# A change to a kernel

A Trainium2 kernel in raw Bass. Each change is traced through the code before it is run; then its result is given, and at the end why.

## The inputs

From the reference program:

~~~python
D_MODEL = 1024
BATCH = 1
SEQ = 512
DEPTH = 2
N_MIXERS = 2
N_RET_LAYERS = (DEPTH + 1) // 2
N_DSA_LAYERS = DEPTH // 2
D_FF = 2816
RMS_EPS = 1e-6
RET_HEADS = 4
RET_DK = D_MODEL // RET_HEADS
RET_DV = 2 * RET_DK
RET_CHUNK = 128
ROT_BASE = 10000.0
RET_IN = 2 * RET_HEADS * RET_DK + 2 * RET_HEADS * RET_DV
DSA_HEADS = 8
DSA_HEAD_DIM = D_MODEL // DSA_HEADS
DSA_Q_RANK = 256
DSA_KV_RANK = 256
IDX_HEADS = 8
IDX_DIM = 64
TOPK_MAX = 256
Q_BLOCK = 128
DSA_IN = DSA_Q_RANK + DSA_KV_RANK + IDX_DIM + IDX_HEADS
kernel_name = 'hybrid_retention_dsa_macaron'
_drawn_inputs = setup_inputs
def setup_inputs(seed: int = 0) -> dict:
    key = jax.random.key(seed)
    ks = iter(jax.random.split(key, 32))
    def w(shape, fan_in):
        return jax.random.normal(next(ks), shape, jnp.float32) * (fan_in ** -0.5)
    def gain(shape):
        return 1.0 + 0.02 * jax.random.normal(next(ks), shape, jnp.float32)
    NR, ND = N_RET_LAYERS, N_DSA_LAYERS
    return {
        'x': jax.random.normal(next(ks), (BATCH, SEQ, D_MODEL), jnp.float32),
        'norm_ffn1': gain((DEPTH, D_MODEL)),
        'w_ffn1_in': w((DEPTH, D_MODEL, 2 * D_FF), D_MODEL),
        'w_ffn1_out': w((DEPTH, D_FF, D_MODEL), D_FF),
        'norm_mix': gain((DEPTH, D_MODEL)),
        'norm_ffn2': gain((DEPTH, D_MODEL)),
        'w_ffn2_in': w((DEPTH, D_MODEL, 2 * D_FF), D_MODEL),
        'w_ffn2_out': w((DEPTH, D_FF, D_MODEL), D_FF),
        'ret_w_in': w((NR, D_MODEL, RET_IN), D_MODEL),
        'ret_w_out': w((NR, RET_HEADS * RET_DV, D_MODEL), RET_HEADS * RET_DV),
        'dsa_w_in': w((ND, D_MODEL, DSA_IN), D_MODEL),
        'dsa_q_norm': gain((ND, DSA_Q_RANK)),
        'dsa_kv_norm': gain((ND, DSA_KV_RANK)),
        'dsa_w_uq': w((ND, DSA_Q_RANK, DSA_HEADS * DSA_HEAD_DIM), DSA_Q_RANK),
        'dsa_w_qidx': w((ND, DSA_Q_RANK, IDX_HEADS * IDX_DIM), DSA_Q_RANK),
        'dsa_kidx_g': gain((ND, IDX_DIM)),
        'dsa_kidx_b': 0.02 * jax.random.normal(next(ks), (ND, IDX_DIM), jnp.float32),
        'dsa_w_uk': w((ND, DSA_KV_RANK, DSA_HEADS, DSA_HEAD_DIM), DSA_KV_RANK),
        'dsa_w_uv': w((ND, DSA_KV_RANK, DSA_HEADS, DSA_HEAD_DIM), DSA_KV_RANK),
        'dsa_w_out': w((ND, DSA_HEADS * DSA_HEAD_DIM, D_MODEL), DSA_HEADS * DSA_HEAD_DIM),
        'final_norm': gain((D_MODEL,)),
    }
def setup_inputs(seed=0):
    import zlib
    import numpy as np
    out = dict(_drawn_inputs(seed))
    spreads = {}
    factors = {'norm_ffn1': 3.043,
     'norm_ffn2': 4.071,
     'dsa_q_norm': 5.059,
     'dsa_kv_norm': 8.0,
     'dsa_kidx_g': 5.427,
     'dsa_kidx_b': 5.04,
     'final_norm': 2.95}
    for name, (base, spread) in spreads.items():
        noise = np.random.default_rng([zlib.crc32(name.encode()), seed]).standard_normal(out[name].shape)
        drawn = base * np.exp(spread * noise) if base else spread * noise
        out[name] = __import__('jax').numpy.asarray(drawn.astype(out[name].dtype))
    for name, factor in factors.items():
        out[name] = (out[name] * factor).astype(out[name].dtype)
    return out
~~~

## The kernel

This version passes the check below. Parts that the changes do not touch are left out, as marked.

~~~python
from contextlib import ExitStack
import numpy as np
import concourse.bass as bass
from concourse import mybir
P = 128
D_MODEL, SEQ, D_FF = 1024, 512, 2816
EPS = 1e-6
CHUNKS = D_MODEL // P
BLOCKS = SEQ // P
FF_TILES = D_FF // P
RET_HEADS, RET_DK, RET_DV = 4, 256, 512
ROT_BASE = 10000.0
RET_TILES = RET_HEADS * RET_DV // P
V_TILES = RET_DV // P
HEADS, HEAD_DIM = 8, 128
# ... lines 16 to 20 left out
UNSELECTED = -1.0e37
UNIT = 2048
# ... lines 23 to 39 left out
HALF_CHUNKS, HALF_SEQ = CHUNKS // 2, SEQ // 2
# ... lines 41 to 50 left out
OUT_SLOTS = 4
# ... lines 52 to 88 left out
    through = RET_LOADS[n][:RET_LOADS[n].index(key) + 1]
# ... lines 90 to 101 left out
def build(nc, ctx, x_in, w_ffn_in, w_ffn_out, w_ret_in, w_ret_out, w_dsa, w_dsa_idx,
# ... lines 103 to 105 left out
    def at(name, offset, width, dtype=FP32):
        return nc.alloc_sbuf_tensor_at(name, [P, width], dtype, offset=offset)
# ... lines 108 to 130 left out
    SUM = HALF_CHUNKS * HALF_SEQ
# ... lines 132 to 148 left out
    ones = at("ones", post + 16384 + chunk + 4 * P, P)
# ... lines 150 to 165 left out
    sum_part = at("sum_part", gated_at + 12 * chunk, HALF_CHUNKS * HALF_SEQ)
# ... lines 167 to 172 left out
    top = gated_at
    def place(name, width, dtype=FP32):
        nonlocal top
        t = at(name, top, width, dtype)
        top += (4 * width + 31) // 32 * 32
# ... lines 178 to 181 left out
    temp_at = top
# ... lines 183 to 185 left out
    scores_at = top
# ... lines 187 to 192 left out
    scores_hi = at("scores_hi", top, from_key[BLOCKS], FP32R)
    ret_r_norm = at("ret_r_norm", top, SEQ)
    assert top + 4 * from_key[BLOCKS] <= room
# ... lines 196 to 201 left out
    top = arena = gated_at + 2 * 4 * UNIT
    q_heads = place("q_heads", HEADS * SEQ)
    o_hi = nc.alloc_sbuf_tensor_at("o_hi", [P, HEADS * SEQ], FP32R, offset=arena)
    k_heads = place("k_heads", HEADS * SEQ)
    v_at = top
# ... lines 207 to 209 left out
    uq_hi = nc.alloc_sbuf_tensor_at("uq_hi", [P, UNIT], FP32R, offset=v_at - 16384)
    uq_lo = nc.alloc_sbuf_tensor_at("uq_lo", [P, UNIT], FP32R, offset=v_at - 8192)
    uq_raw = nc.alloc_sbuf_tensor_at("uq_raw", [P, UNIT], FP32, offset=v_at - 24576)
# ... lines 213 to 218 stand in the diff
    select_bias = place("select_bias", to_query[BLOCKS])
    probs_at = top
    probs_t = [place(f"probs_t{n}", SEQ) for n in range(3)]
# ... lines 222 to 229 left out
    minus_max = place("minus_max", 4)
    row_sum = place("row_sum", 4)
    row_inv = place("row_inv", 4)
    dsa_temp = place("dsa_temp", 4 * SEQ)
# ... lines 234 to 239 stand in the diff
    assert top <= post + 16384
    squares_at = {"ffn": at("ffn_square", post + 3 * chunk, SEQ),
                  "ret": ret_square, "dsa": dsa_square}
    bank = [ctx.enter_context(nc.psum_tensor(f"bank{n}", [P, SEQ], FP32)) for n in range(8)]
    def sem(name):
        return ctx.enter_context(nc.semaphore(name))
# ... lines 246 to 285 left out
        sem("latent_hi_made"), sem("latent_lo_made"), sem("k_idx_made"))
    q_idx_done, q_idx_hi_made, q_idx_lo_made = sem("q_idx_done"), sem("q_idx_hi_made"), sem("q_idx_lo_made")
    k_zeroed, k_idx_hi_made, k_idx_lo_made = sem("k_zeroed"), sem("k_idx_hi_made"), sem("k_idx_lo_made")
    dots_done, relu_done = sem("dots_done"), sem("relu_done")
# ... lines 290 to 295 stand in the diff
        sem("logits_done"), sem("max_done"), sem("exp_done"), sem("probs_done"))
    idx_copied, idx_turned = sem("idx_copied"), sem("idx_turned")
    probs_turned, probs_t_copied = sem("probs_turned"), sem("probs_t_copied")
    early_out_done, early_updated = sem("early_out_done"), sem("early_updated")
    o_done, o_hi_made, o_lo_made = sem("o_done"), sem("o_hi_made"), sem("o_lo_made")
# ... lines 301 to 322 left out
    DSA_BLOCKS = range(TOP_K // P, BLOCKS)
    DOTS = [(b, hh) for b in DSA_BLOCKS for hh in range(IDX_HEADS)]
    DOT_BANKS = (4, 5, 6, 7)
# ... lines 326 to 331 stand in the diff
    EARLY_OUT = 17
    RESULT_AT = [4 * q + (4 if 4 * q + 5 == EARLY_OUT else 5) for q in range(len(STEPS) // 4 - 1)]
    POOL_SPLITS = (DSA_UNITS - DSA_OUT_UNITS - 2, DSA_UNITS)
# ... lines 335 to 350 left out
    def tile(t, i):
        return t[:, i * P:(i + 1) * P]
# ... lines 353 to 383 left out
        before = sum(UNITS_OF[k] for k in SUBLAYERS[:s] if k != "ffn")
# ... lines 385 to 419 left out
    def ret_source(kind, h, i):
# ... lines 421 to 424 left out
        elif kind == "o":
            n, i = (((0, 3), (0, 3), (0, 1), (2, 3))[h][i // 2]), i % 2
        elif h == 0:
# ... lines 428 to 457 left out
    def step_bufs(i):
        keys = P * (STEPS[i][0] + 1)
        return (keys, bank[(2, 0, 1)[i % 3]][:, :keys], cols(dsa_temp, i % 4)[:, :keys],
                bank[3 + i % 2][:, :keys], probs_t[i % 3][:, :keys], slice(i % 4, i % 4 + 1))
    def four_heads(t, q):
        part = t[:, :].rearrange("p (h t) -> p h t", h=HEADS)
# ... lines 464 to 469 stand in the diff
        return bank[d % 2][:, :HALF_SEQ]
    @block.sync
    def _(sp):
# ... lines 473 to 493 left out
        for s, kind in enumerate(SUBLAYERS):
            u0, g0 = FIRST_UNIT[s], groups_before(s)
            if kind == "ffn":
# ... lines 497 to 500 left out
                elif SUBLAYERS[s - 1] == "ffn":
                    sp.wait_ge(unit_done, u0 - 1)
                elif SUBLAYERS[s - 1] == "ret":
                    sp.wait_ge(ret_part_used, ret_product(RET_HEADS - 1, "S4w22"))
                else:
                    sp.wait_ge(o_lo_made, len(STEPS) // 4)
# ... lines 507 to 516 left out
                elif s > 0:
# ... lines 518 to 533 left out
                for n in range(FFN_OUT_UNITS):
                    if n == 0:
                        sp.wait_ge(part_used, parts_through(f, GROUPS - 1, PRODUCTS.index("S2T2")))
                    elif n == 1:
                        sp.wait_ge(part_used, parts_through(f, GROUPS - 1, PRODUCTS.index("S3T3")))
                    elif n == 2:
                        sp.wait_ge(part_used, parts_through(f, GROUPS - 1, PRODUCTS.index("x22T4")))
                    elif n == 3:
# ... lines 542 to 547 left out
            elif kind == "ret":
# ... lines 549 to 576 left out
                for h in range(RET_HEADS):
# ... lines 578 to 581 left out
                    elif after < RET_HEADS:
# ... lines 583 to 598 left out
                    elif after < RET_HEADS:
# ... lines 600 to 636 left out
    def _(pool):
        nc.gpsimd.memset(minus_half[:, :], -0.5).then_inc(consts_made, 1)
        nc.gpsimd.memset(ones[:, :], 1.0).then_inc(consts_made, 1)
# ... lines 640 to 661 left out
        for s, kind in enumerate(SUBLAYERS):
# ... lines 663 to 669 left out
            if kind == "dsa":
# ... lines 671 to 723 left out
                    if n == 1:
                        split_unit(u0 + 7)
                split_unit(u0 + 8)
# ... lines 727 to 733 stand in the diff
                        n = i - EARLY_OUT - 1
                        split_half(u0 + DSA_UNITS - 2 + n // 2, n % 2)
            if kind == "ffn":
# ... lines 737 to 740 left out
    def _(act):
        copy = ACT.Copy
        def split_unit(u, pair=0):
# ... lines 744 to 751 left out
            elif n >= 2 and SUBLAYERS[stage_of(u)] != "ffn":
                act.wait_ge(unit_done, u - 1 + 2 * pair)
            nc.scalar.activation(hi[:, :size], raw[:, :size], copy).then_inc(w_hi_made, 1)
        def split_part(f, h, source, ready=None):
# ... lines 756 to 759 left out
            nc.scalar.activation(in_four(part_hi[part_slot(h)]), source, copy).then_inc(part_hi_made, 1)
# ... lines 761 to 765 left out
        def split_ret(kind, h, i):
            n = ret_part(kind, h, i)
            source, of = ret_source(kind, h, i)
            if 2 <= n < 6:
                act.wait_ge(unit_done, FIRST_UNIT[SUBLAYERS.index("ret")] - (1 if n < 4 else 0))
            elif n >= 6:
                act.wait_ge(ret_part_used, n - 3)
            if of is None:
                act.wait_ge(first_loaded["qk".index(kind)], 16)
            elif kind == "g" and "T" in PRODUCTS[i // 2]:
                before = 2 * ("S1T1", "S2T2", "S3T3", "x22T4").index(PRODUCTS[i // 2])
                act.wait_ge(sums_made, 8 * (g0 + h) + before + i % 2 + 1)
            else:
                act.wait_ge(ret_quad_loaded[of], ret_load_count(of, (kind, h)))
            nc.scalar.activation(ret_part_bufs(kind, h, i)[0], source, copy).then_inc(ret_hi_made, 1)
        def stream_hi(norm, k):
            nc.scalar.activation(cols(xn_hi, k), cols(x_res, k), copy, scale=gain(norm, k))\
                .then_inc(xn_hi_made, 1)
        def copy_broadcast(which, to):
            act.wait_ge(broadcast_done, broadcast_count(which))
            nc.scalar.activation(to[:, :], bank[STAT_BANK][:, :], copy).then_inc(r_ready, 1)
# ... lines 787 to 789 left out
        def scaled_copy(s, k):
            nc.scalar.activation(cols(ret_sum_part, k, HALF_SEQ), cols(x_res, HALF_CHUNKS + k)[:, HALF_SEQ:],
                                 copy, scale=gain(s, HALF_CHUNKS + k)).then_inc(x22_scaled, 1)
# ... lines 793 to 805 left out
        for s, kind in enumerate(SUBLAYERS):
# ... lines 807 to 809 left out
            if kind == "ffn":
# ... lines 811 to 816 left out
                for k in range(HALF_CHUNKS):
                    nc.scalar.activation(cols(sum_part, k, HALF_SEQ), cols(x_res, HALF_CHUNKS + k)[:, HALF_SEQ:],
                                         copy, scale=gain(s, HALF_CHUNKS + k)).then_inc(x22_scaled, 1)
# ... lines 820 to 826 left out
                def sum_hi(n):
                    nc.scalar.activation(s_hi[n][:, :], s_raw[n][:, :], copy).then_inc(s_hi_made, 1)
# ... lines 829 to 840 left out
                def copy_product(g, i, to, copied):
                    act.wait_ge(part_used, parts_through(f, g, i))
                    for t in range(2):
                        nc.scalar.activation(to[t][:, :], bank[(0, 4)[i] + t][:, :], copy).then_inc(copied, 1)
                def store_turned(g, half):
                    for n in range(2):
# ... lines 847 to 849 left out
                        nc.scalar.activation(to[:, first:first + 2, HALF_SEQ * half:HALF_SEQ * (half + 1)],
                                             bank[6 + n][:, :].rearrange("p (n t) -> p n t", n=2), copy)\
                            .then_inc(gated_stored, 1)
                def store_rest():
                    for n in range(2):
                        act.wait_ge(gated_turned, turned0 + n + 1)
                        nc.scalar.activation(cols(gated_raw, REST[n]), bank[6 + n][:, :], copy)\
                            .then_inc(gated_stored, 1)
                def rest_gate():
                    act.wait_ge(part_used, parts_through(f, 0, -1))
                    act.wait_ge(r_col_done, stat_count(("norm", s)))
                    for t in range(BLOCKS):
                        both = bank[(6, 7, 2, 3)[t]][:, :].rearrange("p (n a c) -> p n a c", n=2, a=2)
                        nc.scalar.activation(rest_of(t), both[:, :, 0, :], ACT.Silu, scale=r_col[:, t:t + 1])\
                            .then_inc(rest_gate_made, 1)
                def gate_1(g):
                    for t in range(2):
                        act.wait_ge(gate1_summed, 2 * (g0 + g) + t + 1)
                        nc.scalar.activation(p1[t][:, :], p1[t][:, :], ACT.Silu, scale=r_col[:, t:t + 1])\
                            .then_inc(gate1_made, 1)
                def gate_2(g):
                    for t in range(2):
                        act.wait_ge(gate2_summed, 2 * (g0 + g) + t + 1)
                        nc.scalar.activation(u2[t][:, :], u2[t][:, :], ACT.Silu, scale=r_col[:, 2 + t:3 + t])\
                            .then_inc(gate2_made, 1)
                def gated_hi_of(order):
                    for n in GATED_ORDER[order]:
                        if n < 8:
                            act.wait_ge(part_used, parts_through(f, GROUPS - 1, PRODUCTS.index("S4w22")))
                        elif n < 12:
# ... lines 880 to 885 left out
                        nc.scalar.activation(gated_hi[n][:, :], cols(gated_raw, n), copy)\
                            .then_inc(gated_hi_made, 1)
                def s3_hi():
                    act.wait_ge(s_made, 13 * m + 13)
                    for k in range(HALF_CHUNKS):
                        nc.scalar.activation(cols(s_hi[2], k, HALF_SEQ), cols(s_raw[2], k, HALF_SEQ), copy,
                                             scale=gain(s, k)).then_inc(s_hi_made, 1)
# ... lines 893 to 949 left out
                for d in range(CHUNKS):
# ... lines 951 to 953 left out
                    for n in (2 * d + 2, 2 * d + 3):
                        if d > 1 and n < FFN_OUT_UNITS:
                            split_unit(u0 + n)
                        elif n >= FFN_OUT_UNITS and not last:
                            if SUBLAYERS[s + 1] == "ffn":
                                rest(s + 1, n - FFN_OUT_UNITS)
                            elif SUBLAYERS[s + 1] == "ret":
                                split_ret("q", 0, n - FFN_OUT_UNITS)
                            elif n == FFN_OUT_UNITS:
# ... lines 963 to 969 left out
                elif not last and SUBLAYERS[s + 1] == "dsa":
                    split_unit(u0 + FFN_OUT_UNITS + 1)
            elif kind == "ret":
                def sum_hi(n, made):
                    act.wait_ge(s_made, 13 * m + made)
                    raw = ret_s2 if n == 1 else s_raw[n]
                    nc.scalar.activation(s_hi[n][:, :], raw[:, :], copy).then_inc(s_hi_made, 1)
                def s3_hi():
                    act.wait_ge(s_made, 13 * m + 13)
                    for k in range(HALF_CHUNKS):
                        nc.scalar.activation(cols(s_hi[2], k, HALF_SEQ), cols(s_raw[2], k, HALF_SEQ), copy,
                                             scale=gain(s, k)).then_inc(s_hi_made, 1)
# ... lines 982 to 984 left out
                def copy_product(h, i, to, copied):
                    act.wait_ge(ret_part_used, ret_product(h, PRODUCTS[i]))
                    for t in range(2):
                        nc.scalar.activation(to[t][:, :], bank[(0, 4)[i] + t][:, :], copy).then_inc(copied, 1)
                def gates(h, to, summed, made, first):
                    for t in range(2):
                        act.wait_ge(summed, 2 * (g0 + h) + t + 1)
                        nc.scalar.activation(to[t][:, :], to[t][:, :], ACT.Silu,
                                             scale=r_col[:, first + t:first + t + 1]).then_inc(made, 1)
                def scale_values(h, to, made, first):
                    for t in range(2):
                        act.wait_ge(made, 2 * (g0 + h) + t + 1)
                        nc.scalar.activation(cols(v_hi, first + t), to[t][:, :], copy,
                                             scale=r_col[:, first + t:first + t + 1]).then_inc(v_scaled, 1)
                def scores_high(h):
                    act.wait_ge(scores_decayed, BLOCKS * (h + 1))
                    nc.scalar.activation(scores_hi[:, :], scores[:, :], copy).then_inc(scores_hi_made, 1)
                def turned_hi(h):
                    for n in range(V_TILES):
                        act.wait_ge(ret_turned, V_TILES * h + n + 1)
                        nc.scalar.activation(cols(turned_parts(h)[0], n), bank[E_BANKS[n]][:, :], copy)\
                            .then_inc(turned_hi_made, 1)
                for h in range(RET_HEADS):
# ... lines 1008 to 1014 left out
                    elif h < RET_HEADS - 1:
# ... lines 1016 to 1050 left out
                    for n, b in enumerate(reversed(range(BLOCKS))):
# ... lines 1052 to 1054 left out
                        nc.scalar.activation(ret_square[:, :], bank[E_BANKS[b]][:, :], ACT.Square,
                                             accum_out=head_sum[:, b:b + 1]).then_inc(ret_squared, 1)
# ... lines 1057 to 1065 left out
            else:
                def square_latents(part):
                    for b in range(BLOCKS):
                        n, at = part * BLOCKS + b, 2 * part * BLOCKS + b
                        nc.scalar.activation(cols(latents, n, RANK), latent_columns(part, b), ACT.Square,
                                             scale=r_col[:, b:b + 1], accum_out=sum_sq[:, at:at + 1])\
                            .then_inc(latents_squared, 1)
                def latent_parts(part):
                    for n in (2 * part, 2 * part + 1):
                        act.wait_ge(latents_turned, n + 1)
                        nc.scalar.activation(latent_hi[n][:, :], latent_bank(n)[:, :], copy,
                                             scale=gains[:, 7 * CHUNKS + n:7 * CHUNKS + n + 1])\
                            .then_inc(latent_hi_made, 1)
                act.wait_ge(unit_done, u0 + 1)
                nc.scalar.activation(idx_copy[:IDX_COLS, :], bank[6][:IDX_COLS, :], copy)\
# ... lines 1081 to 1084 left out
                for b in range(BLOCKS):
                    nc.scalar.activation(cols(k_tok, b, IDX_DIM),
                                         bank[4][:, b * IDX_COLS:b * IDX_COLS + IDX_DIM], copy,
                                         scale=r_col[:, b:b + 1], accum_out=k_mean[:, b:b + 1])\
                        .then_inc(k_copied, 1)
                act.wait_ge(k_centred, BLOCKS)
                for b in range(BLOCKS):
                    nc.scalar.activation(cols(dsa_diagonal, b, IDX_DIM), cols(k_tok, b, IDX_DIM), ACT.Square,
                                         accum_out=sum_sq[:, BLOCKS + b:BLOCKS + b + 1])\
# ... lines 1094 to 1099 left out
                for n in range(2):
                    nc.scalar.activation(k_idx_hi[n][own_rows(n), :], k_idx[own_rows(n), :], copy)\
# ... lines 1102 to 1105 left out
                for m in range(Q_IDX_TILES):
                    act.wait_ge(q_idx_done, m + 1)
                    nc.scalar.activation(cols(q_idx_hi, m)[:, P:], bank[DOT_BANKS[m]][:, P:], copy)\
                        .then_inc(q_idx_hi_made, 1)
                def relu(c):
# ... lines 1111 to 1114 left out
                    elif c >= IDX_HEADS + 4 and (c - 4) % IDX_HEADS == 0:
                        act.wait_ge(dots_weighed, c - 3 - IDX_HEADS)
                    elif c >= IDX_HEADS + 4:
                        act.wait_ge(dots_added, added_through(c - 4))
                    nc.scalar.activation(dots_of(c), bank[DOT_BANKS[c % 4]][:, :keys],
                                         ACT.Relu, scale=IDX_DIM ** -0.5).then_inc(relu_done, 1)
                def weigh(c):
# ... lines 1122 to 1126 left out
                    nc.scalar.activation(to, dots_of(c), copy, scale=head_weight(c)).then_inc(dots_weighed, 1)
# ... lines 1128 to 1133 left out
                def scale_key_latents():
                    act.wait_ge(r_col3_done, 4)
                    for b in range(BLOCKS):
                        nc.scalar.activation(cols(latents, BLOCKS + b, RANK), latent_columns(1, b), copy,
                                             scale=r_col3[:, 2 * BLOCKS + b:2 * BLOCKS + b + 1])\
                            .then_inc(latents_scaled, 1)
# ... lines 1140 to 1147 stand in the diff
                    else:
                        act.wait_ge(unit_done, u0 + 6 + j // 8)
                    to = (q_heads, k_heads, v_heads)[j // 8]
                    nc.scalar.activation(cols(to, j % 8), bank[PROJ_BANKS[j]][:, :], copy)\
# ... lines 1152 to 1160 left out
                    elif j == 4:
                        latent_parts(1)
                    elif j == 5:
                        split_unit(u0 + 7)
                    elif j in (14, 19):
# ... lines 1166 to 1168 left out
                def copy_probs_t(i):
                    _, _, _, turned, to, _ = step_bufs(i)
                    act.wait_ge(probs_turned, i + 1)
                    if i >= 3:
# ... lines 1173 to 1182 stand in the diff
                        exps(i + 2)
                    if i in RESULT_AT:
                        result_hi(RESULT_AT.index(i))
                    if i in (EARLY_OUT, EARLY_OUT + 2):
                        split_unit(u0 + DSA_UNITS - 2 + (i - EARLY_OUT) // 2)
                result_hi(len(STEPS) // 4 - 1)
# ... lines 1189 to 1196 left out
    def _(dve):
# ... lines 1198 to 1252 left out
        def first_s1(s, k):
            dve.wait_ge(x22_scaled, HALF_CHUNKS * sums_before(s) + k + 1)
            nc.vector.scalar_tensor_tensor(
                cols(s_raw[0], k, HALF_SEQ), cols(x_res, k)[:, HALF_SEQ:], gain(s, k),
                cols(ret_sum_part, k, HALF_SEQ), ALU.mult, ALU.subtract).then_inc(s_made, 1)
        def first_s2(s, k):
            dve.wait_ge(s_made, 13 * sums_before(s) + (k + 1 if k < HALF_CHUNKS - 1 else 2 * k + 1))
            nc.vector.scalar_tensor_tensor(
                cols(ret_s2, k, HALF_SEQ), cols(x_res, k)[:, :HALF_SEQ],
                minus_gains[:, bass.ds(s * CHUNKS + k, 1)],
                cols(s_raw[0], k, HALF_SEQ), ALU.mult, ALU.add).then_inc(s_made, 1)
# ... lines 1264 to 1273 left out
        for s, kind in enumerate(SUBLAYERS):
# ... lines 1275 to 1280 left out
            if kind == "ffn":
# ... lines 1282 to 1287 left out
                def make_s1():
                    for k in range(HALF_CHUNKS):
                        dve.wait_ge(x22_scaled, HALF_CHUNKS * m + k + 1)
                        nc.vector.scalar_tensor_tensor(
                            cols(s_raw[0], k, HALF_SEQ), cols(x_res, k)[:, HALF_SEQ:], gain(s, k),
                            cols(sum_part, k, HALF_SEQ), ALU.mult, ALU.subtract).then_inc(s_made, 1)
                def make_s2():
                    for k in range(HALF_CHUNKS):
                        dve.wait_ge(s_made, 13 * m + k + 1)
                        nc.vector.scalar_tensor_tensor(
                            cols(s_raw[1], k, HALF_SEQ), cols(x_res, k)[:, :HALF_SEQ], minus_gain(k),
                            cols(s_raw[0], k, HALF_SEQ), ALU.mult, ALU.add).then_inc(s_made, 1)
                def make_s4():
                    for k in range(HALF_CHUNKS):
                        dve.wait_ge(s_made, 13 * m + 4 + k + 1)
                        nc.vector.scalar_tensor_tensor(
                            cols(s_raw[3], k, HALF_SEQ), cols(x_res, HALF_CHUNKS + k)[:, :HALF_SEQ],
                            gain(s, HALF_CHUNKS + k), cols(s_raw[1], k, HALF_SEQ), ALU.mult, ALU.add)\
                            .then_inc(s_made, 1)
                def make_s3():
                    x = x_res[:, :HALF_CHUNKS * SEQ].rearrange("p (k t) -> p k t", k=HALF_CHUNKS)
                    nc.vector.tensor_tensor(s_raw[2][:, :].rearrange("p (k t) -> p k t", k=HALF_CHUNKS),
                                            x[:, :, :HALF_SEQ], x[:, :, HALF_SEQ:], ALU.subtract)\
# ... lines 1311 to 1316 left out
                def s3_lo():
                    for k in range(HALF_CHUNKS):
                        dve.wait_ge(s_hi_made, 7 * m + s3_hi + k + 1)
                        nc.vector.scalar_tensor_tensor(
                            cols(s_lo[2], k, HALF_SEQ), cols(s_raw[2], k, HALF_SEQ), gain(s, k),
                            cols(s_hi[2], k, HALF_SEQ).bitcast(FP32), ALU.mult, ALU.subtract)\
                            .then_inc(s_lo_made, 1)
                def product_lo(g, i, halves=range(2)):
                    n = {"x11w11": 0, "S1T1": 0, "S2T2": 0, "x12w21": 3, "S3T3": 1, "S4w22": 2, "x22T4": 3}
                    for half in halves:
                        split_part(f, part_of(g, i, half), quad_half(n[PRODUCTS[i]], half))
                def add_quads(g, to, other, after, summed=None, halves=range(2)):
                    dve.wait_ge(quad_loaded[to], 16 * (GROUPS * f + g + 1))
                    dve.wait_ge(quad_loaded[other], 16 * (GROUPS * f + g + 1))
                    for half in halves:
# ... lines 1332 to 1532 left out
            elif kind == "ret":
# ... lines 1534 to 1668 left out
                for h in range(RET_HEADS):
# ... lines 1670 to 1682 left out
                    elif inner:
# ... lines 1684 to 1761 left out
            else:
# ... lines 1763 to 1847 left out
                def minimum(i):
                    b, _ = STEPS[i]
                    _, logits, probs, _, _, at = step_bufs(i)
                    if b in DSA_BLOCKS:
                        dve.wait_ge(bias_made, DSA_BLOCKS.index(b) + 1)
                    dve.wait_ge(logits_done, i + 1)
                    if i >= 4:
                        dve.wait_ge(probs_turned, i - 3)
                    nc.vector.tensor_tensor_reduce(
                        out=probs, in0=logits, in1=select_bias[:, to_query[b]:to_query[b + 1]],
                        scale=-HEAD_DIM ** -0.5, scalar=-UNSELECTED, op0=ALU.add, op1=ALU.min,
                        accum_out=minus_max[:, at]).then_inc(max_done, 1)
# ... lines 1860 to 1871 left out
                    mark_8(middle_block)
                choice_to_bias(middle_block)
                dve.wait_ge(causal_done, 5)
# ... lines 1875 to 1897 stand in the diff
                    dve.wait_ge(early_out_done, d + 1)
                    to = cols(x_res, d)[:, :HALF_SEQ]
                    nc.vector.tensor_tensor(to, early_out(), to, ALU.add).then_inc(early_updated, 1)
                def late_update(d):
                    to = cols(x_res, d)[:, HALF_SEQ:]
                    nc.vector.tensor_tensor(to, late_out(d), to, ALU.add).then_inc(x_updated, 1)
                for i in range(len(STEPS)):
                    invert(i)
                    if i == CHOICE_STEP:
                        for n in range(ROUNDS_AT[i]):
# ... lines 1908 to 1915 stand in the diff
                        if n > 0:
                            mark_8(last_block)
                        find_8(last_block)
                    if 0 <= i - EARLY_OUT < CHUNKS:
                        early_update(i - EARLY_OUT)
                result_lo(len(STEPS) // 4 - 1)
# ... lines 1922 to 1952 left out
    def _(pe):
        mm = nc.tensor.matmul
        def product(to, slot, at, hi, lo, start, stop, width=P, of=None):
            w_hi_of, w_lo_of = of if of is not None else (w_hi[slot], w_lo[slot])
            mm(to, w_hi_of[:, at:at + width], hi, start=start, stop=False)
            mm(to, w_hi_of[:, at:at + width], lo, start=False, stop=False)
            return mm(to, w_lo_of[:, at:at + width], hi, start=False, stop=stop)
        def product_of_parts(to, hi, lo, slot, kk, start, stop):
            part = slice(kk * P, (kk + 1) * P)
            mm(to, hi, in_four(part_hi[slot])[:, :, part], start=start, stop=False)
            mm(to, hi, in_four(part_lo[slot])[:, :, part], start=False, stop=False)
            return mm(to, lo, in_four(part_hi[slot])[:, :, part], start=False, stop=stop)
        def product_by_token(to, hi, lo, slot, at, width, start, stop):
            mm(to, hi, w_hi[slot][:, at:at + width], start=start, stop=False)
            mm(to, hi, w_lo[slot][:, at:at + width], start=False, stop=False)
            return mm(to, lo, w_hi[slot][:, at:at + width], start=False, stop=stop)
# ... lines 1969 to 1975 left out
        def sum_over_features(which):
            pe.wait_ge(squares_done, squares_before(which) + square_ops(which))
            for b in range(BLOCKS):
                done = mm(bank[stat_bank(which)][:, b:b + 1], tile(square_sum, b), ones[:, :1], start=True,
                          stop=True)
            done.then_inc(stat_done, 1)
        def broadcast(which):
            pe.wait_ge(diagonal_done, broadcast_count(which))
            mm(bank[STAT_BANK][:, :], ones[:, :], ret_diagonal[:, :], start=True, stop=True)\
                .then_inc(broadcast_done, 1)
        pe.wait_ge(consts_made, 4)
        for n in range(14):
            mm(bank[STAT_BANK][:, :P], identity[:, :], ones[:, :], start=True, stop=True)
        for s, kind in enumerate(SUBLAYERS):
# ... lines 1990 to 1992 left out
            if kind == "ffn":
# ... lines 1994 to 2073 left out
                def out_product(d, n, i, start, stop):
                    return product(bank[OUT_BANKS[d]][:, :], None, GATED_ORDER[i] % HALF_TILES * P,
                                   gated_hi[GATED_ORDER[i]][:, :], cols(gated_lo, GATED_ORDER[i]), start, stop,
                                   of=(out_hi[n % OUT_SLOTS], out_lo[n % OUT_SLOTS]))
# ... lines 2078 to 2091 left out
                for d in range(2, CHUNKS):
# ... lines 2093 to 2096 left out
                    for half in range(2):
                        pe.wait_ge(w_lo_made, u0 + 2 * d + half + 1)
                        if s == len(SUBLAYERS) - 1 and (d, half) == (CHUNKS - 1, 1):
                            final = ("norm", len(SUBLAYERS))
                            pe.wait_ge(squares_done, squares_before(final) + square_ops(final))
                            for b in range(BLOCKS):
                                done = mm(bank[STAT_BANK][:, b:b + 1], tile(square_sum, b), ones[:, :1],
# ... lines 2104 to 2108 left out
            elif kind == "ret":
                pe.wait_ge(x_updated, CHUNKS * s - 1)
                def project(h, kind):
                    first = (4, 2)["qk".index(kind)]
                    for i in range(2):
# ... lines 2114 to 2116 left out
                        for k in range(CHUNKS):
                            if n == 0:
                                pe.wait_ge(xn_lo_made, CHUNKS * s + k + 1)
                            done = product(bank[first + i][:, :], None, k * P, cols(xn_hi, k), cols(xn_lo, k),
                                           k == 0, k == CHUNKS - 1, of=(hi, lo))
# ... lines 2122 to 2154 left out
                def key_scores(h):
                    pe.wait_ge(qk_rotated, 2 * h + 2)
                    for j in (0, 1, 3, 2):
                        for n in range(2):
                            done = mm(scores_to(j), tile(k_rot, n * BLOCKS + j),
                                      q_rot[:, n * SEQ + P * j:(n + 1) * SEQ], start=n == 0, stop=n == 1)
                        done.then_inc(scores_done, 1)
                def head_results(h):
# ... lines 2163 to 2166 left out
                    for b, j in ((3, 3), (3, 2), (2, 2), (3, 1), (3, 0), (2, 1), (2, 0), (1, 1), (1, 0), (0, 0)):
                        at = slice(from_key[j] + P * (b - j), from_key[j] + P * (b - j + 1))
                        pe.wait_ge(v_lo_made, BLOCKS * h + (j + 2) % BLOCKS + 1)
                        mm(bank[E_BANKS[b]][:, :], scores_hi[:, at], cols(v_hi, j), start=j == b, stop=False)
                        mm(bank[E_BANKS[b]][:, :], scores_lo[:, at], cols(v_hi, j), start=False, stop=False)
                        done = mm(bank[E_BANKS[b]][:, :], scores_hi[:, at], v_lo[j][:, :], start=False, stop=j == 0)
# ... lines 2173 to 2181 left out
                def head_out(h, d):
# ... lines 2183 to 2188 left out
                    elif d >= 4:
                        pe.wait_ge(head_updated, CHUNKS * h + d - 3)
                    for k in range(V_TILES):
                        if d == 0:
                            pe.wait_ge(turned_lo_made, V_TILES * h + k + 1)
                        done = product(bank[head_out_bank(h, d)][:, :], None, k * P, cols(hi, k), cols(lo, k),
                                       k == 0, k == V_TILES - 1, of=parts)
                    done.then_inc(ret_part_used if d % 2 else head_half_done, 1)
                for h in range(RET_HEADS):
# ... lines 2198 to 2208 left out
                    elif h > 0:
# ... lines 2210 to 2214 left out
                    elif h < RET_HEADS - 1:
# ... lines 2216 to 2241 left out
            else:
# ... lines 2243 to 2300 left out
                def dots(c):
# ... lines 2302 to 2309 left out
                    mm(to, q_idx_hi[:, queries], k_idx_hi[n][:, :keys], start=True, stop=False)
                    mm(to, q_idx_hi[:, queries], k_idx_lo[n][:, :keys], start=False, stop=False)
                    mm(to, q_idx_lo[:, queries], k_idx_hi[n][:, :keys], start=False, stop=True)\
# ... lines 2313 to 2319 left out
                def logits(i):
                    b, h = STEPS[i]
# ... lines 2322 to 2325 left out
                    mm(step_bufs(i)[1], tile(q_heads, h * BLOCKS + b),
                       k_heads[:, h * SEQ:h * SEQ + P * (b + 1)], start=True, stop=True)\
                        .then_inc(logits_done, 1)
                for j in range(3 * 8):
# ... lines 2330 to 2342 left out
                    for n in range(2):
                        if j < 16:
                            lat = 2 * (j // 8) + n
                            done = product(to, slot, (j % 8 * 2 + n) * P, latent_hi[lat][:, :],
                                           latent_lo[lat][:, :], n == 0, n == 1,
                                           of=(uq_hi, uq_lo) if j < 8 else None)
# ... lines 2349 to 2357 left out
                        turn_latents(1)
                def turn_probs(i):
                    b, _ = STEPS[i]
# ... lines 2361 to 2368 stand in the diff
                        done = nc.tensor.transpose(tile(turned, j), tile(probs, j), identity[:, :])
                    done.then_inc(probs_turned, 1)
                def results(i):
# ... lines 2372 to 2378 stand in the diff
                    done.then_inc(o_done, 1)
                pe.wait_ge(proj_copied, 3 * 8)
                def out_products(to, d, tokens, ks):
                    u = u0 + DSA_UNITS - DSA_OUT_UNITS + d // 2
                    pe.wait_ge(w_lo_made, u + 1)
                    for k in ks:
                        done = product(to, None, (d % 2 * HEADS + k) * P, cols(o_hi, k)[:, tokens],
                                       cols(o_lo, k)[:, tokens], k == 0, k == HEADS - 1,
                                       of=unit_bufs(u)[1:])
                    return done
                early, late = slice(0, HALF_SEQ), slice(HALF_SEQ, SEQ)
                for i in range(len(STEPS)):
                    d = i - EARLY_OUT
                    if 0 < d < CHUNKS:
                        pe.wait_ge(early_updated, d)
                        out_products(early_out(), d, early, range(HEADS)).then_inc(early_out_done, 1)
                    turn_probs(i)
                    if i + 3 < len(STEPS):
                        logits(i + 3)
                    if d == 0:
                        pe.wait_ge(o_lo_made, 4)
                        out_products(early_out(), d, early, range(HEADS)).then_inc(early_out_done, 1)
                    if i >= 1:
                        results(i - 1)
                results(len(STEPS) - 1)
                pe.wait_ge(o_lo_made, 7)
                for d in range(2):
                    out_products(late_out(d), d, late, range(HEADS // 2))
                pe.wait_ge(o_lo_made, 8)
                for d in range(CHUNKS):
                    if d >= 2:
                        pe.wait_ge(x_updated, CHUNKS * s + d - 1)
                    ks = range(HEADS // 2, HEADS) if d < 2 else range(HEADS)
                    out_products(late_out(d), d, late, ks).then_inc(unit_done if d % 2 else half_done, 1)
        final = ("norm", len(SUBLAYERS))
        def keep_busy(count):
            for n in range(count):
                mm(bank[1][:, :P], identity[:, :], ones[:, :], start=True, stop=True)
        keep_busy(7)
        pe.wait_ge(last_squared, 1)
        for b in range(BLOCKS):
            done = mm(bank[STAT_BANK][:, BLOCKS + b:BLOCKS + b + 1], tile(last_temp, b), ones[:, :1], start=True,
# ... lines 2421 to 2424 left out
        mm(bank[0][:, :], ones[:, :], last_diagonal[:, :], start=True, stop=True).then_inc(broadcast_done, 1)
# ... lines 2426 to 2453 left out
        for at in (0, qk):
# ... lines 2455 to 2502 left out
~~~

## The check

Each version is built for the chip and then run in the instruction-level simulator with its race detector on. The run must end, and the outputs must be finite and agree with the reference within bounds. A version can fail by a data race, a semaphore race, a deadlock, NaN or inf, wrong values, a read of memory that it has not written, or a refusal by the build. The simulator fills memory that was never written with NaN and refuses most reads of bytes that still belong to an earlier tile.

## Change 1, to the kernel above

~~~diff
--- before.py
+++ after.py
@@ -213,6 +213,7 @@
     o_lo = nc.alloc_sbuf_tensor_at("o_lo", [P, HEADS * SEQ], FP32R, offset=top)
     latent_hi = [place(f"latent_hi{n}", SEQ, FP32R) for n in range(4)]
     latent_lo = [place(f"latent_lo{n}", SEQ, FP32R) for n in range(4)]
+    sums_inv = at("sums_inv", top, SEQ)
     k_idx = place("k_idx", SEQ)
     q_idx_hi = place("q_idx_hi", IDX_HEADS * IDX_DIM // P * SEQ, FP32R)
     idx_scores = place("idx_scores", to_query[BLOCKS])
@@ -234,6 +235,7 @@
     k_at = (probs_at, probs_at + 4 * SEQ, probs_at + 8 * SEQ, top)
     k_idx_hi, k_idx_lo = ([nc.alloc_sbuf_tensor_at(f"{name}{n}", [P, SEQ], FP32R, offset=k_at[i + n])
                            for n in range(2)] for name, i in (("k_idx_hi", 0), ("k_idx_lo", 2)))
+    o_norm = at("o_norm", top, SEQ)
     idx_copy = place("idx_copy", SEQ)
     dsa_square = place("dsa_square", SEQ)
     dsa_diagonal = place("dsa_diagonal", SEQ)
@@ -290,6 +292,7 @@
     weighted, dots_weighed, dots_added = sem("weighted"), sem("dots_weighed"), sem("dots_added")
     inverted = sem("inverted")
     pool_probs_done = sem("pool_probs_done")
+    sums_inverted, o_normed = sem("sums_inverted"), sem("o_normed")
     causal_done, bias_made = sem("causal_done"), sem("bias_made")
     proj_done, proj_copied = sem("proj_done"), sem("proj_copied")
     logits_done, max_done, exp_done, probs_done = (
@@ -326,6 +329,8 @@
     PROJ_BANKS = [(0, 1)[j % 2] if j < 16 else (4, 5, 6, 7)[j % 4] for j in range(3 * 8)]
     STEPS = [(b, h) for b in range(BLOCKS) for h in range(HEADS)]
     POOL_STEPS = range(2 * HEADS, 3 * HEADS)
+    LATE_QUADS = 3
+    LATE_STEPS = 4 * LATE_QUADS
     ROUNDS_AT = {17: 2, 18: 2, 19: 2, 20: 2, 21: 2, 22: 2}
     EARLY_ROUNDS = TOP_K // 8 - sum(ROUNDS_AT.values())
     CHOICE_STEP = max(ROUNDS_AT)
@@ -464,6 +469,13 @@
         return part[:, 4 * (q % 2):4 * (q % 2) + 4, P * (q // 2):P * (q // 2 + 1)]
     def results_bank(q):
         return bank[5 + q % 2]
+    def late_sums(i):
+        if i // 4 == 1:
+            return tile(bank[3 + i % 2], 2 + i % 4 // 2)
+        return tile(bank[7], i % 4)
+    def results_of(q):
+        of = o_norm if q < LATE_QUADS else results_bank(q)
+        return of[:, :].rearrange("p (h t) -> p h t", h=4)
     def early_out():
         return bank[7][:, :HALF_SEQ]
     def late_out(d):
@@ -727,7 +739,7 @@
                 split_unit(u0 + 9)
                 for i in POOL_STEPS:
                     _, _, probs, _, _, at = step_bufs(i)
-                    pool.wait_ge(inverted, i + 1)
+                    pool.wait_ge(inverted, i + 1 - LATE_STEPS)
                     nc.gpsimd.tensor_scalar(probs, probs, row_inv[:, at], None, ALU.mult)\
                         .then_inc(pool_probs_done, 1)
                     if 1 <= i - EARLY_OUT < 5:
@@ -1140,8 +1152,12 @@
                 def exps(i):
                     _, _, probs, _, _, at = step_bufs(i)
                     act.wait_ge(max_done, i + 1)
-                    nc.scalar.activation(probs, probs, ACT.Exp, bias=minus_max[:, at], scale=-1.0,
-                                         accum_out=row_sum[:, at]).then_inc(exp_done, 1)
+                    if i < LATE_STEPS:
+                        nc.scalar.activation(probs, probs, ACT.Exp, bias=minus_max[:, at], scale=-1.0)\
+                            .then_inc(exp_done, 1)
+                    else:
+                        nc.scalar.activation(probs, probs, ACT.Exp, bias=minus_max[:, at], scale=-1.0,
+                                             accum_out=row_sum[:, at]).then_inc(exp_done, 1)
                 for j in range(3 * 8):
                     if j % 8 < 7:
                         act.wait_ge(proj_done, 7 * (j // 8) + j % 8 + 1)
@@ -1173,10 +1189,11 @@
                         act.wait_ge(o_done, i - 2)
                     nc.scalar.activation(to, turned, copy).then_inc(probs_t_copied, 1)
                 def result_hi(q):
-                    act.wait_ge(o_done, 4 * (q + 1))
-                    nc.scalar.activation(four_heads(o_hi, q),
-                                         results_bank(q)[:, :].rearrange("p (h t) -> p h t", h=4), copy)\
-                        .then_inc(o_hi_made, 1)
+                    if q < LATE_QUADS:
+                        act.wait_ge(o_normed, q + 1)
+                    else:
+                        act.wait_ge(o_done, 4 * (q + 1))
+                    nc.scalar.activation(four_heads(o_hi, q), results_of(q), copy).then_inc(o_hi_made, 1)
                 for i in range(len(STEPS)):
                     copy_probs_t(i)
                     if i + 2 < len(STEPS):
@@ -1875,23 +1892,40 @@
                 minimum(0)
                 minimum(1)
                 for n in range(EARLY_ROUNDS):
+                    if n == EARLY_ROUNDS - 1:
+                        minimum(2)
                     find_8(last_block)
                     mark_8(last_block)
+                def norm_results(q):
+                    dve.wait_ge(o_done, 4 * (q + 1))
+                    if q > 0:
+                        dve.wait_ge(o_lo_made, q)
+                    if q == 1:
+                        halves = sums_inv[:, :].rearrange("p (c n t) -> p n c t", c=2, n=2)
+                        for n in range(2):
+                            of = bank[3 + n][:, HALF_SEQ:].rearrange("p (c t) -> p c t", c=2)
+                            nc.vector.reciprocal(halves[:, n, :, :], of).then_inc(sums_inverted, 1)
+                    else:
+                        nc.vector.reciprocal(sums_inv[:, :], bank[7][:, :]).then_inc(sums_inverted, 2)
+                    dve.wait_ge(sums_inverted, 2 * (q + 1))
+                    nc.vector.tensor_tensor(o_norm[:, :], results_bank(q)[:, :], sums_inv[:, :], ALU.mult)\
+                        .then_inc(o_normed, 1)
                 def invert(i):
                     at = step_bufs(i)[-1]
+                    if i < LATE_STEPS:
+                        return
                     dve.wait_ge(exp_done, i + 1)
                     nc.vector.reciprocal(row_inv[:, at], row_sum[:, at]).then_inc(inverted, 1)
                     if i - 1 in ROUNDS_AT and i - 1 != CHOICE_STEP:
                         mark_8(last_block)
                     if i not in POOL_STEPS:
                         probs = step_bufs(i)[2]
-                        dve.wait_ge(inverted, i + 1)
+                        dve.wait_ge(inverted, i + 1 - LATE_STEPS)
                         nc.vector.tensor_scalar(probs, probs, row_inv[:, at], None, ALU.mult)\
                             .then_inc(probs_done, 1)
                 def result_lo(q):
                     dve.wait_ge(o_hi_made, q + 1)
-                    nc.vector.tensor_tensor(four_heads(o_lo, q),
-                                            results_bank(q)[:, :].rearrange("p (h t) -> p h t", h=4),
+                    nc.vector.tensor_tensor(four_heads(o_lo, q), results_of(q),
                                             four_heads(o_hi, q).bitcast(FP32), ALU.subtract)\
                         .then_inc(o_lo_made, 1)
                 def early_update(d):
@@ -1908,8 +1942,10 @@
                             find_8(last_block)
                             mark_8(last_block)
                         choice_to_bias(last_block)
-                    if i + 2 < len(STEPS):
+                    if 0 < i < len(STEPS) - 2:
                         minimum(i + 2)
+                    if i - 1 in [4 * q + 4 for q in range(LATE_QUADS)]:
+                        norm_results((i - 5) // 4)
                     if i - 1 in RESULT_AT:
                         result_lo(RESULT_AT.index(i - 1))
                     for n in range(ROUNDS_AT[i] if i in ROUNDS_AT and i != CHOICE_STEP else 0):
@@ -2361,8 +2397,11 @@
                     _, _, probs, turned, _, _ = step_bufs(i)
                     if i in POOL_STEPS:
                         pe.wait_ge(pool_probs_done, POOL_STEPS.index(i) + 1)
-                    else:
-                        pe.wait_ge(probs_done, i + 1 - (len(POOL_STEPS) if i in range(3 * HEADS, 4 * HEADS) else 0))
+                    elif i < LATE_STEPS:
+                        pe.wait_ge(exp_done, i + 1)
+                    else:
+                        pe.wait_ge(probs_done, i + 1 - LATE_STEPS
+                                   - (len(POOL_STEPS) if i in range(3 * HEADS, 4 * HEADS) else 0))
                     if i >= 2:
                         pe.wait_ge(probs_t_copied, i - 1)
                     for j in range(b + 1):
@@ -2372,7 +2411,14 @@
                     b, h = STEPS[i]
                     pe.wait_ge(probs_t_copied, i + 1)
                     if i % 4 == 0 and i >= 8:
-                        pe.wait_ge(o_lo_made, i // 4 - 1)
+                        q = i // 4 - 2
+                        if q < LATE_QUADS:
+                            pe.wait_ge(o_normed, q + 1)
+                        else:
+                            pe.wait_ge(o_lo_made, q + 1)
+                    if i < LATE_STEPS:
+                        for j in range(b + 1):
+                            mm(late_sums(i), ones[:, :], tile(step_bufs(i)[4], j), start=j == 0, stop=j == b)
                     for j in range(b + 1):
                         done = mm(tile(results_bank(i // 4), h % 4), tile(v_heads, j * HEADS + h),
                                   tile(step_bufs(i)[4], j), start=j == 0, stop=j == b)
~~~

### Trace

**Step 1. Inventory, in diff order.**
- `sums_inv` overlays `k_idx`. `o_norm` overlays `idx_copy`, and so also `k_idx_lo[1]`, whose offset is the same `top`.
- New semaphores: `sums_inverted`, `o_normed`.
- `LATE_STEPS` = 12, so steps 0 to 11 (quads 0, 1, 2) are normalised after the value product.
- `late_sums(i)`: quads 0 and 2 go to bank 7, tile i%4; quad 1 goes to tiles 2 and 3 of banks 3 and 4. `results_of` picks `o_norm` or a PSUM bank.
- Pool: the `inverted` count drops by 12.
- ScalarE: no row sum for i < 12; `result_hi` waits on `o_normed` for q < 3.
- VectorE: `minimum(2)` moves into the rounds; `norm_results` is added; `invert` returns early for i < 12.
- TensorE: `turn_probs` waits change; `results` adds the sum matmuls and changes its bank-reuse wait.

**Step 2. Are the overlays dead when written?** The first writes to `sums_inv` and `o_norm` come in `norm_results(0)`, at VectorE trip i = 5. Before that loop VectorE ran 4 rounds of `find_8(last_block)` (EARLY_ROUNDS = 128/8 − 12), which need every dot product of the last block. Those dots read `k_idx_hi` and `k_idx_lo`, which were made from `k_idx` and `idx_copy`. The old contents are therefore spent. Each overlay is SEQ wide, like the tile it covers.

**Step 3. Is the sum correct and laid out as the results?** `mm(late_sums(i), ones[:, :], tile(step_bufs(i)[4], j), ...)` gives, on every partition, the sum over keys per query. The result tile has head dimension on partitions and queries on columns, so the broadcast fits. For quad 1, steps 4, 5, 6, 7 land in bank 3 tile 2, bank 4 tile 2, bank 3 tile 3, bank 4 tile 3. With `"p (c n t) -> p n c t"`, bank 3+n and tile 2+c map to column tile 2c+n, that is 0, 1, 2, 3. The values agree.

**Step 4. Counts.** `inverted` now counts from step 12. Pool step 16 waits for 16+1−12 = 5, met by steps 12 to 16. `probs_done` at step 12 waits for 1; at step 24 it waits for 25−12−8 = 5, after steps 12 to 15 gave four. `sums_inverted` reaches 2, 4, 6: one increment of 2, two of 1, one of 2, all from VectorE and each followed by its wait. The Trainium skill says compute semaphores step by 1; whether a step of 2 is refused by the builder is not shown.

**Step 5. Can it deadlock?** VectorE i = 5 runs `minimum(7)`, then waits for `o_done` 4. TensorE gives that in `results(3)` at its trip 4, after `turn_probs(4)` (`exp_done` 5) and `logits(7)`. ScalarE at i = 5 does `exps(7)`, which needs `minimum(7)`, and then waits for `o_normed` 1. VectorE i = 6 does `result_lo(0)`. At i = 9, `norm_results(1)` waits for `o_done` 8 (TensorE trip 8) and `o_lo_made` 1, already reached. At i = 13 `o_done` 12 comes at TensorE trip 12, whose `turn_probs(12)` needs `probs_done` 1 from VectorE trip 12. No cycle appears in the printed waits. `minimum(2)` needs `logits_done` 3, and the loop's `logits(i + 3)` implies three issued earlier, though that line is left out.

**Step 6. Reuse of banks 5, 6 and 7.** `results(8)` rewrites banks 5 and 7 and waits for `o_normed` 1, which rises after both reads of quad 0. `results(12)` waits for 2 before bank 6; `results(16)` for 3 before bank 5; `results(20)` for `o_lo_made` 4. `early_out` uses bank 7 from step 17, after `o_lo_made` 4. `o_norm` is rewritten only after `o_lo_made` q, which follows `o_hi_made` q. These are ordered.

**Step 7. Are the quad 1 sums preserved in banks 3 and 4?** Steps 8 to 15 transpose 256 columns, tiles 0 and 1, so bytes do not overlap tiles 2 and 3. A clearing start takes away bits, not data, per the Trainium skill's PSUM page. Step 16 reaches tile 2, but waits for pool work behind `inverted` 5, which VectorE issues after `norm_results(1)`. The bytes survive.

**Step 8. What orders other engines' accesses to banks 3 and 4 with the quad 1 read?** VectorE executes `of = bank[3 + n][:, HALF_SEQ:]` and `nc.vector.reciprocal(halves[:, n, :, :], of)` once `o_done` is 8. TensorE raised that in `results(7)` at trip 8. Its next instructions are `turn_probs(9)`, writing bank 4, whose printed waits are `exp_done` 10 and `probs_t_copied` 8. `exps(9)` needs `max_done` 10, and `minimum(9)` ran at VectorE trip 7. None of these follows the reciprocal.

`turn_probs(10)` writes bank 3 and needs `exp_done` 11 and `probs_t_copied` 9. `minimum(10)` ran at VectorE trip 8, so this too is free. `results(8)` between them waits only for `o_normed` 1, not 2. ScalarE's `copy_probs_t(8)` reads bank 3 after `probs_turned` 9, which came just before `results(7)`. That read can also run beside the reciprocal of bank 3.

**Step 9. Do disjoint columns make this safe?** The Trainium skill's PSUM page states that two different engines on one bank and 32-partition quadrant at once raise `PSUM_COLLISION`, disjoint columns and read against read included. All accesses here span 128 partitions. The first ordering of TensorE behind this read is `results(12)` waiting for `o_normed` 2, three steps too late. The surrounding code keeps `early_out` and `late_out` at one half-bank per live product and waits before each reuse, so this sharing is new to the printed path.

**Step 10. ScalarE against TensorE in the same banks.** `late_sums(4)` writes bank 3 only after `probs_t_copied` 5, and the next copy from bank 3 follows `turn_probs(6)`, later on TensorE. That side is ordered, so the hole is the VectorE read alone.

**Step 11. Operand rules.** `tensor_tensor` takes one PSUM input and one SBUF input, and the reciprocal reads PSUM into SBUF. Both are allowed.

**Step 12. Weighing.** Arithmetic, counts, overlays and waits hold. The fault expected first is the unordered sharing of banks 3 and 4 between VectorE's reciprocals and the transposes and copies of steps 8 to 10. The forecast is a bank conflict reported as a data race. The remaining doubt is whether the detector works by bank or only by bytes, since the bytes are disjoint.

Verdict before the run: it fails with a data race (chance of passing: 36 in 100).

### Result

The version failed with a data race.

~~~text
PsumBankConflict: PSUM bank conflict (core 0): DVE READ(bank3) and the earlier PE WRITE(bank3) both use PSUM bank 3, partitions 0-31, and nothing orders them: the earlier instruction is PE instruction #6874 and engine DVE is only synchronized with PE instructions through #6865.
Prior Instruction I-15779 :  PE Matmult out=[dt.float32@bank3_set+128:[[512, 128], [1, 128]]] in=[dt.float32@identity_97_set:[[128, 128], [1, 128]], dt.float32@dsa_temp_216_set+1152:[[2048, 128], [1, 128]]] start_tensor_calc=True stop_tensor_calc=True is_transpose=True tile_size=(128, 128) tile_position=(0, 0)  update:S[probs_turned]++1
Current Instruction I-6994 : DVE Reciprocal wait:S[o_lo_made]>=1 out=[dt.float32@sums_inv_196_set:[[512, 128], [256, 2], [1, 128]]] in=[dt.float32@bank3_set+256:[[512, 128], [1, 256]]]  update:S[sums_inverted]++1
~~~

## Trying a fix

Step 8 found this: the Reciprocal of bank3 after `o_lo_made` 1 meets the `probs_turned` transpose, PE #6874, while DVE knows PE through #6865. Quad 1's sums need a bank without transposes; bank 7 serves, if each late quad waits for the previous `o_normed`. Bank 4 is cured alike.

~~~diff
--- before.py
+++ after.py
@@ -471,6 +471,4 @@
         return bank[5 + q % 2]
     def late_sums(i):
-        if i // 4 == 1:
-            return tile(bank[3 + i % 2], 2 + i % 4 // 2)
         return tile(bank[7], i % 4)
     def results_of(q):
@@ -1901,12 +1899,6 @@
                     if q > 0:
                         dve.wait_ge(o_lo_made, q)
-                    if q == 1:
-                        halves = sums_inv[:, :].rearrange("p (c n t) -> p n c t", c=2, n=2)
-                        for n in range(2):
-                            of = bank[3 + n][:, HALF_SEQ:].rearrange("p (c t) -> p c t", c=2)
-                            nc.vector.reciprocal(halves[:, n, :, :], of).then_inc(sums_inverted, 1)
-                    else:
-                        nc.vector.reciprocal(sums_inv[:, :], bank[7][:, :]).then_inc(sums_inverted, 2)
-                    dve.wait_ge(sums_inverted, 2 * (q + 1))
+                    nc.vector.reciprocal(sums_inv[:, :], bank[7][:, :]).then_inc(sums_inverted, 1)
+                    dve.wait_ge(sums_inverted, q + 1)
                     nc.vector.tensor_tensor(o_norm[:, :], results_bank(q)[:, :], sums_inv[:, :], ALU.mult)\
                         .then_inc(o_normed, 1)
@@ -2411,5 +2403,7 @@
                     b, h = STEPS[i]
                     pe.wait_ge(probs_t_copied, i + 1)
-                    if i % 4 == 0 and i >= 8:
+                    if i in range(4, LATE_STEPS, 4):
+                        pe.wait_ge(o_normed, i // 4)
+                    elif i % 4 == 0 and i >= 8:
                         q = i // 4 - 2
                         if q < LATE_QUADS:
~~~

`results(4)` and `results(8)` now wait for `o_normed` 1 and 2, so TensorE rewrites bank 7 only after both reads of the previous quad. VectorE trips 5 and 9 need only `o_done` 4 and 8 and logits through steps 7 and 11, all issued earlier, so no cycle appears. The remaining risk is a left-out wait or a later fault in the normalised path that the conflict hid; the printed counts make success likely. Chance of passing: 87 in 100.

The patched version passed the check.

The pass confirms that moving quad 1's sums to bank 7 cures the conflict, bank 4's included; the patched version was not run on a chip. It gives up the second place for the sums: `results(4)` and `results(8)` now wait for the previous quad's multiply, where `sums_inverted` 1 and 2 would free bank 7. The forecast's "need only" is false: `minimum` also waits for `probs_turned` 4 and 8, and `norm_results(1)` for `o_lo_made` 1.

## Why change 1 failed

The deciding rule is in the Trainium skill's PSUM page: two engines on one bank and 32-partition quadrant must be ordered, even at disjoint columns. Before the change the printed step loop had only TensorE's transposes and ScalarE's copies in the banks of `turned`, and `probs_turned` with `probs_t_copied` ordered that pair. VectorE had no part in it.

On a chip an actual overlap would raise `PSUM_COLLISION` and can return wrong data, by the same page; not run.

The trace in hindsight. The forecast was right, and step 8 decided it.

Step 9 is false in "The first ordering of TensorE behind this read is `results(12)`". ScalarE's `result_hi(1)` waits for `o_normed` 2 before `copy_probs_t(10)`, so `results(10)`, at trip 11, waits behind it through `probs_t_copied` 11.

Step 12's "transposes and copies of steps 8 to 10" is off: the exposed transposes are those of steps 9, 10 and 11, and the exposed copies those of steps 8 and 9. The transposes of step 8 precede `results(7)`, and the copy of step 10 follows `o_normed` 2.

The result settles the doubt in step 12: between two engines in PSUM the detector works by bank and 32-partition quadrant, not only by bytes. It also shows that the build accepted step 4's increment of 2, which the patched version no longer uses. Step 5 leaned on left-out lines for `logits`; the patched version's pass shows no deadlock there.

To carry over. When a change parks a new value in unused columns of a PSUM bank that other engines still cycle through, check every access to that bank and quadrant by another engine against each new write and read, not only those to the same columns. For each such pair, find the wait that orders one access before the other.
